# A change to a kernel

A Trainium2 kernel in Tile. Each change is traced through the code before it is run; then its result is given, and at the end why.

## The inputs

From the reference program:

~~~python
D_MODEL = 2048
BATCH = 1
SEQ = 256
DEPTH = 2
CTX_LEN = 256
GRID_W = 64
N_MOD = 6
NORM_EPS = 1e-6
NEG_INF = -1e30
ATTN_HEAD_DIM = 128
ATTN_Q_HEADS = (D_MODEL // 2) // ATTN_HEAD_DIM
ATTN_KV_HEADS = max(1, ATTN_Q_HEADS // 4)
ATTN_GROUP = ATTN_Q_HEADS // ATTN_KV_HEADS
WINDOW = 128
ATTN_BLOCK = 128
ROPE_THETA = 10000.0
GDN_HEAD_DIM = 128
GDN_HEADS = (D_MODEL // 2) // GDN_HEAD_DIM
GDN_CONV = 5
DELTA_CHUNK = 64
N_DIR = 2
FOURIER_GROUPS = 8
FOURIER_GROUP_DIM = D_MODEL // FOURIER_GROUPS
FFN_HIDDEN = -(-(8 * D_MODEL) // (3 * 256)) * 256
ATTN_W = ATTN_Q_HEADS * ATTN_HEAD_DIM
KV_W = ATTN_KV_HEADS * ATTN_HEAD_DIM
GDN_W = GDN_HEADS * GDN_HEAD_DIM
IN_SPLITS = (ATTN_W, KV_W, KV_W, 3 * GDN_W, GDN_W, N_DIR * GDN_HEADS, N_DIR * GDN_HEADS)
IN_WIDTH = sum(IN_SPLITS)
IN_OFFSETS = tuple(int(o) for o in np.cumsum(IN_SPLITS)[:-1])
MIX_WIDTH = ATTN_W + GDN_W
kernel_name = 'hybrid_swa_gdn_fourier_dit_trunk'
~~~

The reference program's inputs, by name, type and shape:

~~~text
x: float32 [1, 256, 2048]
c: float32 [1, 2048]
ctx: float32 [1, 256, 2048]
c_ctx: float32 [2048]
w_ada: float32 [2, 2048, 12288]
b_ada: float32 [2, 12288]
g_pre_mix: float32 [2, 2048]
g_post_mix: float32 [2, 2048]
g_pre_ffn: float32 [2, 2048]
g_post_ffn: float32 [2, 2048]
w_in: float32 [1, 2048, 5664]
w_conv: float32 [1, 5, 3072]
attn_sink: float32 [1, 8]
gdn_a_log: float32 [1, 2, 8]
gdn_dt_bias: float32 [1, 2, 8]
gdn_norm: float32 [1, 128]
w_out_mix: float32 [1, 2048, 2048]
w_fourier: float32 [1, 2048, 2048]
w_gate: float32 [2, 2048, 5632]
w_up: float32 [2, 2048, 5632]
w_down: float32 [2, 5632, 2048]
~~~

## The kernel

This version passes the check below. Parts that the changes do not touch are left out, as marked.

~~~python
import math
from contextlib import ExitStack
import numpy as np
import concourse.bass as bass
import concourse.tile as tile
from concourse import mybir
from concourse._compat import with_exitstack
F32 = mybir.dt.float32
F32R = mybir.dt.float32r
BF16 = mybir.dt.bfloat16
AF = mybir.ActivationFunctionType
ALU = mybir.AluOpType
AX = mybir.AxisListType
P = 128
D = 2048
KC = D // P
SEQ = 256
HID = 5632
NJ = HID // 512
JA = 6
EPS = 1e-6
HD = 128
NEG = -1.0e30
SQ = HD ** -0.5
AHEAD = 1
YS = 1.2
XT = {}
HP0 = 0
NTU = 4
KL = 1
NKO = 6
NKG = 6
NKF = 2
NKD = 1
DY = 2
FAHEAD = 6
YF = 18
ORATE = 4.0
F0RATE = 3.9
FRATE = 0
F1RATE = 10.0
LD1 = 3
LD2 = 4
LD3 = 3
LD4 = 6
YSUB = 3
MAN = False
MAN2 = True
GATE = 0
YEV = 1.3
YSQ = 2.5
YH1 = 2
YH2 = 3
PSPLIT = 0.25
NACT = 2
MSHARE = 1.0
MRATE = 4.3
WHO = 'ddddddddgpgdgpgdgggdgdpggdpggpddgdgdgpddgpddgpddgpdpggpdggpdgpdd'
PRE = (1, 1, 2, 3)
XE = 3
RING0 = '4Ara'
RING = 'roa'
SK_EV = 2
SK_M = 1
SK_P = 2
@with_exitstack
def trunk(ctx: ExitStack, tc: tile.TileContext, a: dict, dbg=None, stop=None):
    nc = tc.nc
    if dbg is None:
        dbg = lambda name, ap: None
    sb = ctx.enter_context(tc.tile_pool(name="sb", bufs=1))
    ps = ctx.enter_context(tc.tile_pool(name="ps", bufs=1, space=bass.MemoryType.PSUM))
    dr = ctx.enter_context(tc.tile_pool(name="dr", bufs=2, space=bass.MemoryType.DRAM))
    uid = [0]
    def T(shape, tag, bufs, dt=F32):
        uid[0] += 1
        return sb.tile(list(shape), dt, tag=tag, bufs=bufs, name=f"{tag}_{uid[0]}")
    def C(shape, name, dt=F32):
        return sb.tile(list(shape), dt, tag=name, bufs=1, name=name)
    def big(shape, dt=F32):
        return T(shape, "S16", 4, dt)
    def t4(shape, dt=F32):
        return T(shape, "T4", 2, dt)
    def kch(shape, dt=F32):
        return T(shape, "KCH", 2, dt)
    def ktok(shape, dt=F32):
        return T(shape, "KTOK", 1, dt)
    def vtok(shape, dt=F32):
        return T(shape, "VTOK", 1, dt)
    def zt(shape, dt=F32):
        return T(shape, "ZT", 4, dt)
    def at(shape, dt=F32):
        return T(shape, "A", 2, dt)
    def qch(shape, dt=F32):
        return T(shape, "QCH", 2, dt)
    def e2(shape, dt=F32):
        return T(shape, "E2", 3, dt)
    def c2(shape, dt=F32):
        return T(shape, "C2", 3, dt)
    def acc():
        uid[0] += 1
        return ps.tile([P, 512], F32, tag="acc", bufs=4, name=f"acc_{uid[0]}")
    def sm():
        uid[0] += 1
        return ps.tile([P, 512], F32, tag="sm", bufs=4, name=f"sm_{uid[0]}")
    clock = [0.0]
    def mm(out, l, r, start, stop):
        clock[0] += max(64, int(np.prod(r.shape[1:]))) * (4 if r.dtype == F32 else 1) / 2400.0
        nc.tensor.matmul(out, l, r, start=start, stop=stop)
    def col(n):
        return T([P, 8], "col", 10)[:, 0:n]
    V = nc.vector
    S = nc.scalar
    def split(hi, lo, src):
        S.activation(hi, src, AF.Copy)
        V.tensor_sub(lo, src, hi.bitcast(F32))
    pace = [0.0, 0.0]
    latest = []
    nload = [0]
    def every(us):
        pace[:] = [us, clock[0] + us]
    held = []
    def in_order(on):
        if held:
            held.pop().__exit__(None, None, None)
        if on:
            held.append(tc.manual_schedule(engines={mybir.EngineType.DVE}))
            held[0].__enter__()
    pool_share = [0, 0]
    ahead = []
    seq = []
    def load_w(src, n=1024):
        if not seq and not ahead:
            return load_w1(src, n)
        while seq and len(ahead) < 1 + AHEAD:
            nxt = seq.pop(0)
            ahead.append(load_w1(*nxt) if isinstance(nxt, tuple) else load_w1(nxt))
        return ahead.pop(0)
    def split_strip(srcs, tags, last):
        n = len(tags) // 2
        return [(s_, 1024, tags[2 * i:2 * i + 2]) if i < n else s_ for i, s_ in enumerate(srcs)] + \
            list(srcs[n:len(srcs) - last])
    def load_w1(src, n=1024, keep=()):
        nload[0] += 1
        raw = T([P, 1024], "araw", 2) if pace[1] and not pace[0] and nload[0] % 5 > 2 else T([P, 1024], "raw", 3)
        nc.sync.dma_start(raw[:, :n], src)
        out = []
        for c in range(0, n, 512):
            w = min(512, n - c)
            if keep:
                both = keep[c // 512]([P, 2, 512], F32R)
                hi, lo = both[:, 0], both[:, 1]
            else:
                hi = T([P, 512], "whi", 4, F32R)
                lo = T([P, 512], "wlo", 4, F32R)
            S.activation(hi[:, :w], raw[:, c:c + w], AF.Copy)
            pool_share[1] += pool_share[0]
            eng = V
            if pool_share[1] >= 1.0:
                pool_share[1] -= 1.0
                eng = nc.gpsimd
            eng.tensor_sub(lo[:, :w], raw[:, c:c + w], hi[:, :w].bitcast(F32))
            out.append((hi, lo))
            latest[:] = [lo]
        return out
    ident = C([P, P], "ident")
    nc.sync.dma_start(ident, a["k_ident"])
    c2c = C([P, KC, 2], "c2c")
    nc.sync.dma_start(c2c, a["c_cols"])
    xt = big([P, 2, D])
    ct = big([P, 2, D])
    identb = C([P, P], "identb", BF16)
    V.tensor_copy(identb, ident)
    ones = C([P, P], "ones")
    nc.gpsimd.memset(ones, 1.0)
    epsc = C([P, 1], "epsc")
    nc.gpsimd.memset(epsc, EPS)
    tri = T([P, 2, P], "K1", 3)
    nc.gpsimd.dma_start(tri, a["k_tri"])
    maskd = []
    for d in range(2):
        m = C([P, P], f"mask{d}", BF16)
        V.tensor_scalar(m, tri[:, d, :], -1.0, -NEG, ALU.add, ALU.mult)
        maskd.append(m)
    selr = C([36, 4, P], "selr", F32R)
    sel32 = T([P, 512], "E2", 3)[0:36].rearrange("p (q f) -> p q f", q=4)
    nc.gpsimd.dma_start(sel32, a["k_sel"])
    V.tensor_copy(selr, sel32)
    rowhl = C([36, 512], "rowhl", F32R)
    V.tensor_scalar_mul(rowhl, sel32.rearrange("p q f -> p (q f)"), 0.0)
    mc = C([P, 2, 6, KC], "mc")
    bada = C([P, 2, 6, KC], "bada")
    nc.gpsimd.dma_start(bada, a["b_ada"])
    gains = C([P, 4, 2, KC], "gains")
    nc.gpsimd.dma_start(gains, a["gains"])
    wconv = C([P, 24, 5], "wconv")
    nc.gpsimd.dma_start(wconv, a["w_conv"])
    off16 = C([P, 32], "off16")
    nc.gpsimd.dma_start(off16, a["k_off16"])
    dy = dr.tile([2, 2, 8, 4, 32, 32], F32, tag="dy", name="dy", bufs=1)
    zero = T([P, 512], "C2", 3)
    nc.gpsimd.memset(zero, 0.0)
    for i in range(2):
        nc.gpsimd.dma_start(dy[i].rearrange("d e b r c -> (d e b) (r c)").rearrange("a (b c) -> (a b) c", b=2), zero)
    smallr = C([P, 3, 16], "smallr")
    nc.gpsimd.dma_start(smallr, a["smallr"].partition_broadcast(P))
    gnorm = C([P, 1], "gnorm")
    nc.gpsimd.dma_start(gnorm, a["gnorm"])
    def bcast_cols(dst, cols):
        n = len(cols)
        for q in range(0, n, 4):
            p = sm()
            m = min(4, n - q)
            for i in range(m):
                mm(p[:, i * P:(i + 1) * P], cols[q + i].to_broadcast([P, P]), ident, True, True)
            S.activation(dst(q, m), p[:, 0:m * P], AF.Copy)
    S.activation(c2c, c2c, AF.Silu)
    cb = C([P, 2, 1024], "cb")
    ccb = [ktok([P, 1024]), vtok([P, 1024])]
    bcast_cols(lambda q, m: cb.rearrange("p h f -> p (h f)")[:, q * P:(q + m) * P],
               [c2c[:, k, 0:1] for k in range(KC)])
    bcast_cols(lambda q, m: ccb[q // 8][:, (q % 8) * P:(q % 8 + m) * P],
               [c2c[:, k, 1:2] for k in range(KC)])
    def ada_dot(w, rows, dst, junk):
        V.scalar_tensor_tensor(out=junk, in0=w, scalar=1.0, in1=rows, op0=ALU.mult,
                               op1=ALU.mult, accum_out=dst)
    def ada_units():
        n = 0
        for l in range(2):
            for m in range(2 if l == 0 else 0, 6):
                ac = T([P, KC, 2], "adaacc", 2)
                for k in range(KC):
                    for h in range(2):
                        raw = T([P, 1024], "araw", 2)
                        if GATE and pace[0]:
                            nc.gpsimd.tensor_copy(raw[:, 0:1], latest[0][:, 0:1].bitcast(F32))
                        nc.sync.dma_start(raw, a["ada_d"][n, h])
                        ada_dot(raw, cb[:, h], ac[:, k, h:h + 1], raw)
                        if k == KC - 1 and h == 1:
                            V.tensor_reduce(out=mc[:, l, m], in_=ac, op=ALU.add, axis=AX.X)
                            V.tensor_tensor(out=mc[:, l, m], in0=mc[:, l, m], in1=bada[:, l, m], op=ALU.add)
                        yield
                    n += 1
    ada_it = ada_units()
    ada_n = [0]
    def bg(n):
        for _ in range(n):
            if ada_n[0] < 320:
                next(ada_it)
                ada_n[0] += 1
    def ada_until(mods):
        bg(max(0, 32 * mods - ada_n[0]))
    def rstd(ssq, n, dim, eng=V):
        r = col(n)
        v = col(n)
        eng.tensor_scalar(v, ssq, 1.0 / dim, EPS, ALU.mult, ALU.add)
        S.activation(r, v, AF.Sqrt)
        V.reciprocal(r, r)
        q = col(n)
        eng.tensor_tensor(out=q, in0=r, in1=r, op=ALU.mult)
        eng.tensor_tensor(out=q, in0=q, in1=v, op=ALU.mult)
        eng.tensor_scalar(q, q, -0.5, 1.5, ALU.mult, ALU.add)
        eng.tensor_tensor(out=r, in0=r, in1=q, op=ALU.mult)
        return r
    def rstd_m2(part, last, dim):
        b, r, v, q = (col(1) for _ in range(4))
        V.tensor_scalar(b, part, 1.0 / dim, EPS, ALU.mult, ALU.add)
        S.activation(r, last, AF.Sqrt, scale=1.0 / dim, bias=b)
        V.tensor_scalar(v, last, 1.0 / dim, b, ALU.mult, ALU.add)
        V.reciprocal(r, r)
        V.scalar_tensor_tensor(out=q, in0=r, scalar=v, in1=r, op0=ALU.mult, op1=ALU.mult)
        V.scalar_tensor_tensor(out=r, in0=q, scalar=-3.0, in1=r, op0=ALU.add, op1=ALU.mult)
        return r
    aacc = T([P, KC, 2, 2, 4], "K1", 3)
    nc.gpsimd.memset(aacc, 0.0)
    zz = C([P, 2, 4, 16], "gz")
    zf = zz.rearrange("p a b c -> p (a b c)")
    mk = zf[:, 0:64].rearrange("p (k m s) -> p k m s", k=KC, m=2)
    sc1 = zf[:, 64:96].rearrange("p (k s) -> p k s", k=KC)
    junk = e2([P, 1024], BF16)
    nraw = [0]
    def ada_half(i):
        k, m, h = i // 4, i // 2 % 2, i % 2
        tag, n = {"a": ("araw", 2), "o": ("OG", 2), "z": ("ZT", 4), "r": ("raw", 3), "k": ("KCH", 2), "4": ("T4", 2), "A": ("A", 2)}[RING0[nraw[0]] if nraw[0] < len(RING0) else RING[nraw[0] % len(RING)]]
        nraw[0] += 1
        raw = T([P, 1024], tag, n)
        nc.sync.dma_start(raw, a["ada_s"][i])
        if WHO[i] == "p":
            p = sm()
            for kk in range(8):
                mm(p[:, 0:2], raw[:, kk * P:(kk + 1) * P], c2c[:, h * 8 + kk, :], kk == 0, kk == 7)
            S.activation(aacc[:, k, m, :, 2 * h], p[:, 0:2], AF.Copy)
            return
        ada_dot(raw, cb[:, h], aacc[:, k, m, 0, 2 * h:2 * h + 1], junk)
        if WHO[i] == "d":
            ada_dot(raw, ccb[h], aacc[:, k, m, 1, 2 * h:2 * h + 1], junk)
            return
        for q in range(2):
            pr = c2([P, 512])
            ql = slice(q * 512, (q + 1) * 512)
            nc.gpsimd.tensor_tensor(out=pr, in0=raw[:, ql], in1=ccb[h][:, ql], op=ALU.mult)
            S.activation(pr, pr, AF.Copy, accum_out=aacc[:, k, m, 1, 2 * h + q:2 * h + q + 1])
    xnT = [f([P, 2, 512]) for f in (t4, t4, at, at, kch, kch, zt, zt)]
    ssq = col(4)
    nst = 0
    dg = c2([P, 2, 2, P])
    def turned(i, src, k2s):
        for k2 in k2s:
            p = sm()
            for kk in range(2):
                for t in range(2):
                    k = 2 * k2 + kk
                    mm(p[:, (2 * kk + t) * P:(2 * kk + t + 1) * P], src[:, t, k * P:(k + 1) * P], dg[:, i, t], True, True)
            dst = xnT[k2][:, :, i * 256:(i + 1) * 256]
            if k2 % XE:
                S.activation(dst, p.rearrange("p (k f) -> p k f", k=2), AF.Copy)
            else:
                V.tensor_copy(dst, p.rearrange("p (k f) -> p k f", k=2))
    for i, (src, name) in enumerate(((ct, "ctx"), (xt, "x"))):
        for t in range(2):
            for _ in range(PRE[2 * i + t]):
                ada_half(nst)
                nst += 1
            nc.sync.dma_start(src[:, t], a[name][t])
            S.activation(zt([P, D], BF16), src[:, t], AF.Square, accum_out=ssq[:, 2 * i + t:2 * i + t + 1])
        r0 = rstd(ssq[:, 2 * i:2 * i + 2], 2, D, (V, nc.gpsimd)[HP0])
        for t in range(2):
            (V, nc.gpsimd)[HP0].tensor_scalar_mul(dg[:, i, t], ident, r0[:, t:t + 1])
        if i == 0:
            turned(0, ct, range(NTU))
    turned(0, ct, range(NTU, KC // 2))
    turned(1, xt, range(KC // 2))
    hT = [[big([P, KC, SEQ], F32R) for _ in range(2)] for _ in range(2)]
    def mm3(out, w, wsl, s, k, first, last, off):
        wh, wl = w
        o = out[:, off:off + 256]
        mm(o, wh[:, wsl], hT[s][0][:, k, :], first, False)
        mm(o, wl[:, wsl], hT[s][0][:, k, :], False, False)
        mm(o, wh[:, wsl], hT[s][1][:, k, :], False, last)
    def mm3w(out, w, wsl, k, first, last):
        mm3(out, w, wsl, 1, k, first, False, 0)
        mm3(out, w, wsl, 0, k, False, last, 256)
    p0 = [acc() for _ in range(4)]
    p0q = sm()
    pab = sm()
    p1 = sm()
    def mod_k(k):
        V.tensor_reduce(out=mk[:, k], in_=aacc[:, k], op=ALU.add, axis=AX.X)
        V.tensor_tensor(out=mk[:, k], in0=mk[:, k], in1=bada[:, 0, 0:2, k:k + 1].to_broadcast([P, 2, 2]), op=ALU.add)
        V.tensor_scalar(sc1[:, k], mk[:, k, 1], 1.0, gains[:, 0, 0, k:k + 1], ALU.add, ALU.mult)
        md = e2([P, 2, 256])
        for s in range(2):
            S.activation(md[:, s], xnT[k // 2][:, k % 2, (1 - s) * 256:(2 - s) * 256], AF.Identity,
                         scale=sc1[:, k, s:s + 1], bias=mk[:, k, 0, s:s + 1])
            S.activation(hT[s][0][:, k], md[:, s], AF.Copy)
            nc.gpsimd.tensor_sub(hT[s][1][:, k], md[:, s], hT[s][0][:, k].bitcast(F32))
    wk = {}
    def proj_k(k):
        w = wk.pop(k)
        for b in range(4):
            mm3w(p0[b], w[0], slice(b * P, (b + 1) * P), k, k == 0, k == KC - 1)
        mm3(p0q, w[1], slice(0, P), 0, k, k == 0, False, 0)
        mm3(p0q, w[1], slice(P, 2 * P), 0, k, False, k == KC - 1, 256)
        mm3w(pab[0:32], w[1], slice(2 * P, 2 * P + 32), k, k == 0, k == KC - 1)
        mm3w(p1, w[1], slice(2 * P + 32, 3 * P + 32), k, k == 0, k == KC - 1)
    for k in range(KC + SK_P):
        while nst < min(64, 4 * k + 4):
            ada_half(nst)
            nst += 1
        if 0 <= k - SK_M < KC:
            mod_k(k - SK_M)
        if 0 <= k - SK_P < KC:
            proj_k(k - SK_P)
        if 0 <= k - SK_P + 1 < KC:
            wk[k - SK_P + 1] = load_w(a["w_g0"][k - SK_P + 1], 928)
    def exp_fine(x, shape):
        n = int(np.prod(shape[1:]))
        names = "a b c"[:2 * len(shape) - 3]
        pat = "p (" + names + ") -> p " + names
        dims = {c: v for c, v in zip("abc", shape[1:])}
        v = lambda t: t[:, 0:n].rearrange(pat, **dims) if len(shape) > 2 else t[:, 0:n]
        y, l = v(T([P, 256], "K1", 3)), v(T([P, 256], "K1", 3))
        S.activation(y, x, AF.Exp)
        V.tensor_scalar_max(l, y, 1e-30)
        S.activation(l, l, AF.Ln)
        V.tensor_tensor(out=l, in0=x, in1=l, op=ALU.subtract)
        V.tensor_scalar(l, l, -1e-3, 1e-3, ALU.max, ALU.min)
        V.scalar_tensor_tensor(out=y, in0=l, scalar=1.0, in1=y, op0=ALU.add, op1=ALU.mult)
        return y
    abT = e2([32, 512])
    S.activation(abT, pab[0:32], AF.Copy)
    pabt = sm()
    for c in range(4):
        nc.tensor.transpose(pabt[:, c * 32:(c + 1) * 32], abT[:, c * P:(c + 1) * P], ident[0:32, 0:32])
    pv = pabt[:, 0:128].rearrange("p (c k) -> p c k", c=4)
    V.tensor_tensor(out=zz[:, 0], in0=pv[:, :, 0:16],
                    in1=smallr[:, 0:1, :].to_broadcast([P, 4, 16]), op=ALU.add)
    V.tensor_scalar_mul(zz[:, 1], pv[:, :, 16:32], -1.0)
    za = T([P, 256], "K1", 3)[:, 0:128].rearrange("p (a b c) -> p a b c", a=2, b=4)
    V.tensor_scalar_mul(za, zz, -1.0)
    V.tensor_tensor(out=za, in0=za, in1=zz, op=ALU.min)
    za = exp_fine(za, [P, 2, 4, 16])
    S.activation(za, za, AF.Ln, bias=1.0)
    V.scalar_tensor_tensor(out=zz, in0=zz, scalar=0.0, in1=za, op0=ALU.max, op1=ALU.add)
    ea = exp_fine(smallr[:, 1, :], [P, 16])
    gg = C([P, 4, 8, 2], "gg")
    V.scalar_tensor_tensor(out=gg.rearrange("p c h d -> p c (h d)"), in0=zz[:, 0], scalar=-1.0,
                           in1=ea.unsqueeze(1).to_broadcast([P, 4, 16]), op0=ALU.mult, op1=ALU.mult)
    gc = C([P, 4, 8, 2], "gc")
    gl = C([P, 4, 8, 2], "gl")
    lbmg = C([P, 4, 8, 2], "lbmg")
    egc = C([P, 4, 8, 2], "egc")
    egl = C([P, 4, 8, 2], "egl")
    tri = T([P, 2, P], "K1", 3)
    nc.gpsimd.dma_start(tri, a["k_tri"])
    pgc = sm()
    for d in range(2):
        gd = T([P, 32], "gd", 2)
        V.tensor_copy(gd.rearrange("p (c h) -> p c h", c=4), gg[:, :, :, d])
        mm(pgc[:, d * 32:(d + 1) * 32], tri[:, d, :], gd, True, True)
        mm(pgc[:, 64 + d * 32:96 + d * 32], ones, gd, True, True)
        V.tensor_copy(gc[:, :, :, d], pgc[:, d * 32:(d + 1) * 32].rearrange("p (c h) -> p c h", c=4))
        V.tensor_copy(gl[:, :, :, d], pgc[:, 64 + d * 32:96 + d * 32].rearrange("p (c h) -> p c h", c=4))
    V.scalar_tensor_tensor(out=lbmg.rearrange("p c h d -> p c (h d)"), in0=zz[:, 1], scalar=-1.0,
                           in1=gc.rearrange("p c h d -> p c (h d)"), op0=ALU.mult, op1=ALU.subtract)
    S.activation(egc, gc, AF.Exp)
    S.activation(egl, gl, AF.Exp)
    def conv_silu(p, blk, dst, n):
        ca = c2([P, n, 256])
        pv = p[:, 0:n * 256].rearrange("p (s t) -> p s t", s=n)
        S.activation(ca, pv, AF.Copy, scale=wconv[:, blk, 2:3])
        for j in (0, 1, 3, 4):
            o = j - 2
            lo, hi = max(0, -o), min(256, 256 - o)
            V.scalar_tensor_tensor(out=ca[:, :, lo:hi], in0=pv[:, :, lo + o:hi + o],
                                   scalar=wconv[:, blk, j:j + 1], in1=ca[:, :, lo:hi],
                                   op0=ALU.mult, op1=ALU.add)
        S.activation(dst, ca.rearrange("p s t -> p (s t)"), AF.Silu)
    ogdn = [None, None]
    heads = {}
    lens = C([P, 4, 2, 6], "lens")
    fins_left = {g: 6 for g in range(4)}
    dK = dr.tile([4, P, 2, 512], F32, tag="dK", name="dK", bufs=1)
    dKt = dr.tile([4, P, 2, 512], F32, tag="dKt", name="dKt", bufs=1)
    dVt = dr.tile([4, P, 2, 512], F32, tag="dVt", name="dVt", bufs=1)
    dQ = dr.tile([4, P, 2, 256], F32, tag="dQ", name="dQ", bufs=1)
    def turn(src, dst):
        p = sm()
        for c in range(4):
            nc.tensor.transpose(p[:, c * P:(c + 1) * P], src[:, c * P:(c + 1) * P], ident)
        S.activation(dst, p, AF.Copy)
        return dst
    def fin_k(g, hh, p, H=None):
        kc = e2([P, 512]) if H is None else H["K"][:, hh]
        conv_silu(p, 8 + 2 * g + hh, kc, 2)
        if H is None:
            S.dma_start(dK[g][:, hh], kc)
        yield YF
        kt = turn(kc, e2([P, 512]) if H is None else H["Kt"][:, hh].rearrange("p c f -> p (c f)"))
        if H is None:
            S.dma_start(dKt[g][:, hh], kt)
        sq = c2([P, 4, HD])
        kv_ = kt.rearrange("p (c f) -> p c f", c=4)
        V.tensor_tensor(out=sq, in0=kv_, in1=kv_, op=ALU.mult)
        V.tensor_reduce(out=lens[:, g, hh, 0:4], in_=sq, op=ALU.add, axis=AX.X)
        fins_left[g] -= 1
    def fin_v(g, hh, p, H=None):
        vc = e2([P, 512]) if H is None else H["V"][:, hh]
        conv_silu(p, 16 + 2 * g + hh, vc, 2)
        yield YF
        if H is None:
            S.dma_start(dVt[g][:, hh], turn(vc, e2([P, 512])))
        else:
            turn(vc, H["Vt"][:, hh].rearrange("p c f -> p (c f)"))
        fins_left[g] -= 1
    def fin_q(g, hh, p, H=None):
        qc = c2([P, 256]) if H is None else H["Q"][:, hh]
        conv_silu(p, 2 * g + hh, qc, 1)
        if H is None:
            S.dma_start(dQ[g][:, hh], qc)
        yield YF
        sq = T([P, 256], "K1", 3)
        V.tensor_tensor(out=sq, in0=qc, in1=qc, op=ALU.mult)
        yield 3
        pq = sm()
        for c in range(2):
            mm(pq[:, c:c + 1], sq[:, c * P:(c + 1) * P], ones[:, 0:1], True, True)
        V.tensor_copy(lens[:, g, hh, 4:6], pq[:, 0:2])
        fins_left[g] -= 1
    todo = []
    done = set()
    def add(gen, name=None):
        todo.append([gen, clock[0], name, 0])
    def step():
        while pace[0] and pace[1] <= clock[0]:
            pace[1] += pace[0]
            bg(1)
        for t in list(todo):
            if t[1] <= clock[0]:
                d = next(t[0], None)
                t[3] += 1
                if d is not None:
                    d += XT.get((t[2], t[3]), 0)
                if d is None:
                    todo.remove(t)
                    done.add(t[2])
                else:
                    t[1] = clock[0] + d * YS
    def drain(name=None):
        if name is not None and name in done:
            return
        while todo and (name is None or name not in done):
            clock[0] = max(clock[0], min(t[1] for t in todo))
            step()
    def gdn_proj(g):
        for fin, base, n in ((fin_k, 8, 2), (fin_v, 16, 2), (fin_q, 0, 1)):
            for hh in range(2):
                if (base + hh, g) == (8, 1):
                    continue
                p = acc()
                for hf in range(2):
                    w = load_w(a["w_gdn"][base + 2 * g + hh, hf])
                    for kk in range(8):
                        k = hf * 8 + kk
                        sl = slice(kk % 4 * P, (kk % 4 + 1) * P)
                        if n == 2:
                            mm3w(p, w[kk // 4], sl, k, k == 0, k == KC - 1)
                        else:
                            mm3(p, w[kk // 4], sl, 0, k, k == 0, k == KC - 1, 0)
                        step()
                add(fin(g, hh, p))
        add(gdn_a(g), f"a{g}")
        add(gdn_b(g), f"b{g}")
    def bl(i, n=32):
        return slice(n * i, n * i + n)
    def gdn_a(g):
        while fins_left[g] or (g > 0 and f"a{g - 1}" not in done) or (g > 1 and f"b{g - 2}" not in done):
            yield 1
        if g == 0:
            K, Q = H["K"], H["Q"]
        else:
            K, Q = kch([P, 2, 512]), qch([P, 2, 256])
# ... lines 543 to 547 left out
        def sc_(*shape):
            n = int(np.prod(shape))
            v = gs[:, off[0]:off[0] + n]
            off[0] += n
            if len(shape) == 2:
                return v.rearrange("p (c h) -> p c h", c=shape[0])
            return v.rearrange("p (c h d) -> p c h d", c=shape[0], h=shape[1])
# ... lines 555 to 570 left out
        V.tensor_tensor(out=so2, in0=nk, in1=rq, op=ALU.mult)
# ... lines 572 to 575 left out
        V.tensor_tensor(out=dvs, in0=B, in1=gl[:, :, hs, :], op=ALU.add)
        S.activation(dvs, dvs, AF.Exp)
        prow = sm()
        for c in range(4):
            nc.tensor.transpose(prow[0:4, c * P:(c + 1) * P], R[:, c].rearrange("p h d -> p (h d)"), ident)
        split(rowhl[0:4], rowhl[32:36], prow[0:4, :])
        yield 3
        Z = [zt([P, 4, 2, P]) for _ in range(2)]
        Zv = [Z[d].rearrange("p c h f -> p (c h) f") for d in range(2)]
        A = at([P, 2, 2, 2, P])
        for hh in range(2):
# ... lines 587 to 594 left out
            for d in range(2):
# ... lines 596 to 600 left out
                E = e2([P, 4, P])
# ... lines 602 to 613 left out
        dz = dr.tile([2, 8, 4, 32, 32], F32, tag="dz", name=f"dz{g}")
        S.dma_start(dz.rearrange("d e b r c -> (b r) (d e) c"), Zc.rearrange("p d e c -> p (d e) c"))
        YZ = t4([P, 4, 16, 16])
# ... lines 617 to 624 left out
        V.tensor_tensor(out=Zc.rearrange("p d e c -> p (d e) c"), in0=Zc.rearrange("p d e c -> p (d e) c"),
                        in1=off16.unsqueeze(1).to_broadcast([P, 16, 32]), op=ALU.mult)
        yield LD2
        Y = Y2[:, 0]
# ... lines 629 to 643 left out
    def gdn_b(g):
        while f"a{g}" not in done or (g > 0 and f"b{g - 1}" not in done):
            yield 1
        H = heads[g]
# ... lines 648 to 650 left out
        YD = t4([P, 2, 2, 8, 32])
# ... lines 652 to 682 left out
        Y64 = T([P, 8, 64], "Y64", 1)
# ... lines 684 to 797 left out
    def proj(warr, npair, lhs, tiles, kept=None, nkeep=0, last=0):
# ... lines 799 to 817 left out
    def lhs_x(k, t):
        return tuple(hT[0][i][:, k, t * P:(t + 1) * P] for i in range(2))
    def lhs_kv(k, t):
        s, u = (1, t) if t < 2 else (0, t - 2)
        return tuple(hT[s][i][:, k, u * P:(u + 1) * P] for i in range(2))
    rope = C([P, 2, 3, 64], "rope")
    nc.gpsimd.dma_start(rope, a["k_rope"])
    def do_rope(dst, src, nh, t):
        sv = src.rearrange("p (h f) -> p h f", f=64)
        dv_ = dst.rearrange("p (h f) -> p h f", f=64)
        tmp = e2([P, nh * 2, 64])
        V.tensor_tensor(out=dv_, in0=sv, in1=rope[:, t, 0:1, :].to_broadcast([P, nh * 2, 64]), op=ALU.mult)
        V.tensor_tensor(out=tmp[:, 0::2], in0=sv[:, 1::2], in1=rope[:, t, 1:2, :].to_broadcast([P, nh, 64]), op=ALU.mult)
        V.tensor_tensor(out=tmp[:, 1::2], in0=sv[:, 0::2], in1=rope[:, t, 2:3, :].to_broadcast([P, nh, 64]), op=ALU.mult)
        V.tensor_tensor(out=dv_, in0=dv_, in1=tmp, op=ALU.add)
    dq = dr.tile([2, P, 4, 256], F32, tag="dq", name="dq", bufs=1)
    dk = dr.tile([P, 2, 4, P], F32, tag="dk", name="dk", bufs=1)
    dvv = dr.tile([P, 4, 256], F32, tag="dv", name="dvv", bufs=1)
    dzs = dr.tile([2, 2, P, 512], F32, tag="dzs", name="dzs", bufs=1)
    def fin_kv(pkv):
        for c in range(4):
# ... lines 839 to 847 left out
            for h in range(2):
                nc.tensor.transpose(p[:, h * P:(h + 1) * P], kr[:, h * P:(h + 1) * P], ident)
            ks = T([P, 2, P], "K1", 3)
            V.tensor_copy(ks.rearrange("p h f -> p (h f)"), p[:, 0:256])
            nc.gpsimd.dma_start(dk[:, :, c], ks)
    def fin_qr(kv, pq_):
        for t in range(2):
            qr = c2([P, 512])
            do_rope(qr, pq_[t], 4, t)
            yield 4
            p = sm()
            for h in range(4):
                nc.tensor.transpose(p[:, h * P:(h + 1) * P], qr[:, h * P:(h + 1) * P], ident)
            qs = c2([P, 4, P])
            S.activation(qs.rearrange("p h f -> p (h f)"), p, AF.Copy)
            nc.gpsimd.dma_start(dq[kv][:, :, t * P:(t + 1) * P], qs)
    def fin_z(hf, pz):
        for t in range(2):
            zs = c2([P, 512])
            S.activation(zs, pz[t], AF.Silu)
            nc.gpsimd.dma_start(dzs[hf, t], zs)
        yield 1
    att = {}
    def attend(kv):
        for hp in range(2):
# ... lines 873 to 881 left out
            for i in range(2):
                h = kv * 4 + hp * 2 + i
                for t in range(2):
# ... lines 885 to 900 left out
                    for c in range(4):
                        nc.tensor.transpose(p[:, c * P:(c + 1) * P], pr[:, c * P:(c + 1) * P], ident)
                    PT = e2([P, 4, P])
                    S.activation(PT.rearrange("p c f -> p (c f)"), p, AF.Copy)
# ... lines 905 to 910 left out
    H = dict(K=kch([P, 2, 512]), Kt=ktok([P, 2, 4, HD]), Vt=vtok([P, 2, 4, HD]), Q=qch([P, 2, 256]), V=zt([P, 2, 512]))
# ... lines 912 to 932 left out
    def attend_later(kv):
        while not {"b2", "kv", f"q{kv}"} <= done:
            yield 1
        if not att:
            att["kT"] = zt([P, 2, 512])
            nc.gpsimd.dma_start(att["kT"], dk.rearrange("p h c f -> p h (c f)"))
            att["V"] = zt([P, 4, 256])
            nc.gpsimd.dma_start(att["V"], dvv)
        yield from attend(kv)
# ... lines 942 to 947 left out
    for hf in range(2):
        zs = zt([P, 2, 4, HD])
        sz = col(8)
        for t in range(2):
# ... lines 952 to 955 left out
            V.tensor_reduce(out=sz[:, t * 4:t * 4 + 4], in_=sq, op=ALU.add, axis=AX.X)
        rz = rstd(sz, 8, HD)
        for t in range(2):
            for h in range(4):
                V.scalar_tensor_tensor(out=zs[:, t, h], in0=ogdn[t][:, hf * 4 + h], scalar=rz[:, t * 4 + h:t * 4 + h + 1],
                                       in1=zs[:, t, h], op0=ALU.mult, op1=ALU.mult)
        for hp in range(2):
            p = sm()
            for i in range(2):
                for t in range(2):
                    nc.tensor.transpose(p[:, i * 256 + t * P:i * 256 + t * P + P], zs[:, t, hp * 2 + i], ident)
            h = 8 + hf * 4 + hp * 2
            hi = mrg[0][:, h:h + 2].rearrange("p h f -> p (h f)")
# ... lines 969 to 976 left out
    def make_row(gate, gain):
        gcol = T([P, KC], "gcol", 1)
        V.scalar_tensor_tensor(out=gcol, in0=gate, scalar=-0.5, in1=gain, op0=ALU.mult, op1=ALU.mult)
        rows = [T([P, 1024], "OG", 2) for _ in range(2)]
        bcast_cols(lambda q, m: rows[q // 8][:, (q % 8) * P:(q % 8 + m) * P], [gcol[:, k:k + 1] for k in range(KC)])
        return rows
    def evac_y(t, p, y, ssy, n, add_, rows):
        dst = y[:, t, n * 512:(n + 1) * 512]
        if ssy is None:
            S.activation(dst, p, AF.Copy)
            return
        src = p
        if add_:
            V.tensor_tensor(out=dst, in0=p, in1=dst, op=ALU.add)
            src = dst
        S.activation(T([P, 512], "K1", 3, BF16), src, AF.Square, accum_out=ssy[:, t, n:n + 1])
        V.tensor_tensor(out=dst, in0=src, in1=rows[n // 2][:, (n % 2) * 512:(n % 2) * 512 + 512], op=ALU.mult)
    def fin_y(pt, *args):
        yield YEV
        for t, p in pt.items():
            evac_y(t, p, *args)
            yield 0.7
    def out_proj(warr, npair, lhs, y, rows, add_, x, mods, nkeep, emit=None):
        ssy = T([P, 2, 4], "ssy", 2)
        dg = T([P, 4, P], "St", 1)
        def tail(t, p):
            s1 = col(1)
# ... lines 1004 to 1021 left out
            r = rstd_m2(s1, sq[:, 2:3], D)
            V.tensor_scalar(dg[:, t], ident, r, -0.5, ALU.mult, ALU.mult)
            yield 0.5
        for n in range(3):
# ... lines 1026 to 1036 left out
        for n in range(3):
            done.discard(f"y{n}")
        return dg
    def pre_norm(x, dg, l, m, gain):
        sc = T([P, KC], "psc", 1)
        V.scalar_tensor_tensor(out=sc, in0=mc[:, l, m + 1], scalar=1.0, in1=gain, op0=ALU.add, op1=ALU.mult)
        hi, lo = big([P, KC, SEQ], F32R), big([P, KC, SEQ], F32R)
        def piece(t):
# ... lines 1045 to 1047 left out
            for k4 in range(KC // 4):
                p = sm()
                for i in range(4):
                    k = k4 * 4 + i
                    mm(p[:, i * P:(i + 1) * P], x[:, t, k * P:(k + 1) * P], dg[:, t], True, True)
                md = e2([P, 4, P])
                for i in range(4):
                    k = k4 * 4 + i
                    scale, shift, src = sc[:, k:k + 1], mc[:, l, m, k:k + 1], p[:, i * P:(i + 1) * P]
                    if i < NACT:
                        S.activation(md[:, i], src, AF.Identity, scale=scale, bias=shift)
                    else:
                        V.tensor_scalar(md[:, i], src, scale, shift, ALU.mult, ALU.add)
                ks = slice(k4 * 4, k4 * 4 + 4)
                S.activation(hi[:, ks, ts_], md, AF.Copy)
# ... lines 1063 to 1065 left out
        def hsl(k, t):
            while made[t][1] < min(KC, (k // 4 + 2) * 4):
                next(made[t][0])
                made[t][1] += 4
            return hi[:, k, t * P:(t + 1) * P], lo[:, k, t * P:(t + 1) * P]
        return hsl
    def ffn(l, x, dg, y, rows_of, us, emit=None):
        hsl = pre_norm(x, dg, l, 3, gains[:, 2, l])
        def fin_hid(sg, pu, hh, hl):
            yield YH1
# ... lines 1076 to 1079 left out
            for t in range(2):
                p = sm()
                for i in range(4):
                    nc.tensor.transpose(p[:, i * P:(i + 1) * P], hv[t][:, i * P:(i + 1) * P], ident)
                pv = p.rearrange("p (i f) -> p i f", i=4)
                S.activation(hh[:, :, t * P:(t + 1) * P], pv, AF.Copy)
# ... lines 1086 to 1107 left out
            def lhs_h(k, t):
                drain(f"hid{js[k // 4]}")
                return tuple(hid[k // 4][i][:, k % 4, t * P:(t + 1) * P] for i in range(2))
# ... lines 1111 to 1128 left out
    def plan_out(warr, npair, nkeep, first):
        seq.extend(warr(n)[q] for n in range(3) for q in range(npair))
        seq.extend(split_strip([warr(3)[q] for q in range(npair)], free[first:first + 2 * nkeep], KL))
    plan_out(lambda n: a["w_out"][n], 8, NKO, 0)
    for l in range(2):
# ... lines 1134 to 1141 left out
        plan_out(lambda n: a["w_dn"][l, n, 2 * JA:], 2 * (NJ - JA), NKD, 10)
    dg = out_proj(lambda n: a["w_out"][n], 8, lhs_m, yb, rows, False, xr, 3, NKO)
    dbg("x1", xr)
    if stop == "x1":
        return
    dft = []
    def load_dft():
        while f"hid{NJ - 2}" not in done:
            yield 1
        raws = [qch([P, 516]), qch([P, 512]), T([P, 512], "Zc", 1)]
        for i, src in enumerate((a["k_dft_d"], a["k_dft_l"][:, 0], a["k_dft_l"][:, 1])):
            nc.sync.dma_start(raws[i], src.rearrange("p k n -> p (k n)"))
        while f"hid{NJ - 1}" not in done:
            yield 1
# ... lines 1156 to 1164 left out
    def rows_0():
        ada_until(4)
        return make_row(mc[:, 0, 5], gains[:, 3, 0])
    add(load_dft(), "dft")
    dg = ffn(0, xr, dg, yb, rows_0, F0RATE)
    dbg("x2", xr)
    if stop == "x2":
        return
    hsl = pre_norm(xr, dg, 1, 0, gains[:, 0, 1])
    drain("dft")
    DD, CL, SL, NS = ([t.rearrange("p (k n) -> p k n", k=2) for t in dft[2 * i:2 * i + 2]] for i in range(4))
# ... lines 1176 to 1178 left out
    def over_d(g, t):
# ... lines 1180 to 1189 left out
        for kc in range(2):
            src = hsl(2 * g + kc, t)
            for x_, y_ in three:
                mm(p[:, 0:258], src[x_], DD[y_][:, kc, :], i == 0, i == 5)
                i += 1
        split(*dst, p[:, 0:258])
# ... lines 1196 to 1225 left out
    lhs_f = lambda k, t: tuple(yt[k // 4][i][:, k % 4, t * P:(t + 1) * P] for i in range(2))
    dg = out_proj(lambda n: a["w_four"][n], 8, lhs_f, yb, rows, False, xr, 9, NKF)
    dbg("x3", xr)
    if stop == "x3":
        return
    def rows_1():
        ada_until(10)
        return make_row(mc[:, 1, 5], gains[:, 3, 1])
    ffn(1, xr, dg, yb, rows_1, F1RATE, emit=lambda t, sl: nc.sync.dma_start(a["out"][t][:, sl], xr[:, t, sl]))
    drain()
def consts():
# ... lines 1237 to 1251 left out
    cols = np.tile(np.arange(64), SEQ // 64)
# ... lines 1253 to 1259 left out
    C_, S_ = np.cos(ph), np.sin(ph)
# ... lines 1261 to 1269 left out
def prep(inp):
# ... lines 1271 to 1282 left out
    sl = []
    for i, f in enumerate(WHO):
        blk = wa[0, i % 2 * 1024:(i % 2 + 1) * 1024, i // 2 % 2, i // 4]
        sl.append(blk.reshape(8, P, P).transpose(1, 0, 2).reshape(P, 1024) if f == "p" else blk.T)
# ... lines 1287 to 1306 left out
    def nk(wm, nn):
        kk = wm.shape[0] // 256
        return c(wm.reshape(kk, 2, P, nn, 512).transpose(3, 0, 2, 1, 4).reshape(nn, kk, P, 1024))
# ... lines 1310 to 1316 left out
_INS = ['x', 'c', 'ctx', 'c_ctx', 'w_ada', 'b_ada', 'g_pre_mix', 'g_post_mix', 'g_pre_ffn', 'g_post_ffn',
        'w_in', 'w_conv', 'attn_sink', 'gdn_a_log', 'gdn_dt_bias', 'gdn_norm', 'w_out_mix', 'w_fourier',
        'w_gate', 'w_up', 'w_down']
def kernel(**inputs):
# ... lines 1321 to 1325 left out
    for n, v in arrays.items():
        a[n] = nc.dram_tensor(f"in_{n}", v.shape, mybir.dt.from_np(v.dtype), kind="ExternalInput").ap()
    a["out"] = nc.dram_tensor("out", (2, P, D), F32, kind="ExternalOutput").ap()
# ... lines 1329 to 1333 left out
~~~

## The check

Each version is built for the chip and then run in the instruction-level simulator with its race detector on. The run must end, and the outputs must be finite and agree with the reference within bounds. A version can fail by a data race, a semaphore race, a deadlock, NaN or inf, wrong values, a read of memory that it has not written, or a refusal by the build. The simulator fills memory that was never written with NaN and refuses most reads of bytes that still belong to an earlier tile. Tile gives a tile its slot at its first write; tiles of one tag take their slots in the order in which the code first writes them, while other ready work may be reordered; a deadlock over slots is found when the kernel is built.

## Change 1, to the kernel above

~~~diff
--- before.py
+++ after.py
@@ -25,8 +25,6 @@
 AHEAD = 1
 YS = 1.2
 XT = {}
-HP0 = 0
-NTU = 4
 KL = 1
 NKO = 6
 NKG = 6
@@ -55,11 +53,11 @@
 NACT = 2
 MSHARE = 1.0
 MRATE = 4.3
-WHO = 'ddddddddgpgdgpgdgggdgdpggdpggpddgdgdgpddgpddgpddgpdpggpdggpdgpdd'
-PRE = (1, 1, 2, 3)
+WHO = 'ddddddddgpgdgpgdgggdgdpggdpggpdddpgdgpddgpddgpddgpdpggpdggpdgpdd'
+PRE = (1, 2, 2, 3)
 XE = 3
-RING0 = '4Ara'
-RING = 'roa'
+RING0 = 'oAakzrraoz'
+RING = 'rozza'
 SK_EV = 2
 SK_M = 1
 SK_P = 2
@@ -250,17 +248,17 @@
                 ada_n[0] += 1
     def ada_until(mods):
         bg(max(0, 32 * mods - ada_n[0]))
-    def rstd(ssq, n, dim, eng=V):
+    def rstd(ssq, n, dim):
         r = col(n)
         v = col(n)
-        eng.tensor_scalar(v, ssq, 1.0 / dim, EPS, ALU.mult, ALU.add)
+        V.tensor_scalar(v, ssq, 1.0 / dim, EPS, ALU.mult, ALU.add)
         S.activation(r, v, AF.Sqrt)
         V.reciprocal(r, r)
         q = col(n)
-        eng.tensor_tensor(out=q, in0=r, in1=r, op=ALU.mult)
-        eng.tensor_tensor(out=q, in0=q, in1=v, op=ALU.mult)
-        eng.tensor_scalar(q, q, -0.5, 1.5, ALU.mult, ALU.add)
-        eng.tensor_tensor(out=r, in0=r, in1=q, op=ALU.mult)
+        V.tensor_tensor(out=q, in0=r, in1=r, op=ALU.mult)
+        V.tensor_tensor(out=q, in0=q, in1=v, op=ALU.mult)
+        V.tensor_scalar(q, q, -0.5, 1.5, ALU.mult, ALU.add)
+        V.tensor_tensor(out=r, in0=r, in1=q, op=ALU.mult)
         return r
     def rstd_m2(part, last, dim):
         b, r, v, q = (col(1) for _ in range(4))
@@ -304,8 +302,8 @@
     ssq = col(4)
     nst = 0
     dg = c2([P, 2, 2, P])
-    def turned(i, src, k2s):
-        for k2 in k2s:
+    def turned(i, src):
+        for k2 in range(KC // 2):
             p = sm()
             for kk in range(2):
                 for t in range(2):
@@ -323,13 +321,11 @@
                 nst += 1
             nc.sync.dma_start(src[:, t], a[name][t])
             S.activation(zt([P, D], BF16), src[:, t], AF.Square, accum_out=ssq[:, 2 * i + t:2 * i + t + 1])
-        r0 = rstd(ssq[:, 2 * i:2 * i + 2], 2, D, (V, nc.gpsimd)[HP0])
+        r0 = rstd(ssq[:, 2 * i:2 * i + 2], 2, D)
         for t in range(2):
-            (V, nc.gpsimd)[HP0].tensor_scalar_mul(dg[:, i, t], ident, r0[:, t:t + 1])
-        if i == 0:
-            turned(0, ct, range(NTU))
-    turned(0, ct, range(NTU, KC // 2))
-    turned(1, xt, range(KC // 2))
+            V.tensor_scalar_mul(dg[:, i, t], ident, r0[:, t:t + 1])
+    turned(0, ct)
+    turned(1, xt)
     hT = [[big([P, KC, SEQ], F32R) for _ in range(2)] for _ in range(2)]
     def mm3(out, w, wsl, s, k, first, last, off):
         wh, wl = w
~~~

### Trace

1. The diff, hunk by hunk.
 - The constants `HP0` and `NTU` go.
 - `WHO` is rewritten. In groups of eight, only the fifth group differs: `gdgdgpdd` becomes `dpgdgpdd`. Index 32 goes g→d and index 33 goes d→p. The length stays 64.
 - `PRE` goes from (1,1,2,3) to (1,2,2,3), so 8 halves are issued before the loop instead of 7.
 - `RING0` becomes `oAakzrraoz` and `RING` becomes `rozza`. Touched tags: OG, A, araw, KCH, ZT, raw.
 - `rstd` loses `eng`; four tensor ops are now fixed on `V`.
 - `turned` loses `k2s` and always runs 8 trips, using `sm` PSUM tiles, `dg` and `xnT`.
 - Both `turned` calls now follow the i loop, and the `dg` scaling is on `V`.

2. `rstd` and the names. With `HP0 = 0`, `(V, nc.gpsimd)[HP0]` was already `V`, so the emitted engines are identical. The printed later call, `rstd(sz, 8, HD)`, passes no engine. No printed line still reads `HP0` or `NTU`. Some lines of `attend`, `proj` and others are left out, and nothing is assumed about them.

3. Ring keys and shapes. The dictionary has a, o, z, r, k, 4, A; every letter in the new strings is a key. Each raw tile is [P,1024] fp32, which is 4096 bytes. ZT already holds `zt([P, D], BF16)` (4096 bytes) and [P,2,512] fp32 (4096). KCH and A hold [P,2,512] fp32 (4096). OG holds [P,1024] rows. No slot grows. The buffer counts 2, 2, 2, 2, 4, 3 equal those of the helper functions, so no tag gains a slot and no space total changes.

4. First trips of the ring. Half 0 takes OG, then `ct` t=0 and a ZT square. Halves 1 (A) and 2 (araw) come next, then `ct` t=1 and its square. Halves 3 (KCH) and 4 (ZT) precede `xt` t=0 and its square. Halves 5 (raw), 6 (raw) and 7 (araw) precede `xt` t=1 and its square. All eight are `d`: each raw tile is read by two `ada_dot` calls into `junk`, or in place of nothing else, and dies there. ZT has seen five short-lived tiles with 4 slots. Each one's last use comes before any later request that needs its slot.

5. Does `xnT` find its slots? Its tiles are named before `turned`, but a slot is given at the first write. That is in `turned(0, ct)`, after all eight halves. The A tile of half 1 and the KCH tile of half 3 have finished by their dots, so `xnT[2..5]` get both slots of each tag. `xnT[6]` and `xnT[7]` take two of four ZT slots. T4 is no longer used by a raw tile, so `xnT[0..1]` take it freely. That closes it.

6. Main loop, with ZT half occupied. `xnT[6]` is read until `mod_k(13)` and `xnT[7]` until `mod_k(15)`. Half 8 is `o` and half 9 is `z`. From 10 on, n%5 gives 10 raw, 11 OG, 12 ZT, 13 ZT, 14 araw. Middle: 32 ZT, 33 ZT, 34 araw. Last: 60 raw, 61 OG, 62 ZT, 63 ZT. Letters A and k never return, so the fully occupied A and KCH tags are not asked again.
 Could ZT requests block behind the two long holders? Two slots remain, and each raw tile is released by work listed before the next ZT request but one. This needs slots taken from whichever are free rather than in strict rotation. The code itself exhibits that: `p0q`, `pab`, `p1` hold three `sm` slots through the loop while many `p` halves reuse the fourth, in the kernel that passes. ZT is the same pattern with two slots to spare.

7. Tiles after the loop. `H["V"]` is a `zt` tile, `H["K"]` a `kch` tile and `H["Q"]` a `qch` tile. They are created after the loop, so their first writes follow half 63, when `mod_k(15)` has read the last `xnT`. `ogdn` starts as `[None, None]` and is filled later. The order per tag is monotone.

8. Loop counts with `nst` = 8. k=0: limit 4, none. k=1: limit 8, none; `mod_k(0)` needs halves 0..3, done. k=2: halves 8..11; `mod_k(1)` needs 4..7, done. k=9: `mod_k(8)` needs 32..35, issued at k=8. k=15 issues 60..63; `mod_k(15)` runs at k=16. Every `aacc` column is written before its reduce.

9. Changed halves 32 and 33 (k=8, m=0, h=0 and 1). Half 32 `d` writes s=0 and s=1 at column 0. Column 1 of s=1, formerly the second g partial, keeps the `memset` zero. Half 33 `p` writes `aacc[:, 8, 0, :, 2]` for both s from `p[:, 0:2]`; column 3 stays zero. Is the DRAM layout still right? `prep` picks by the same string: `if f == "p" else blk.T`. For p, column block kk holds input rows kk·128+p on partition p, which matches `raw[:, kk * P:(kk + 1) * P]` against `c2c[:, h * 8 + kk, :]`. h=1 selects rows 1024..2047 and c2c columns 8..15. The eight matmuls form one group with `kk == 0` starting it, in the fourth `sm` slot, a bank of its own, and a ScalarE copy drains it. The values agree with the dot form to rounding.

10. `turned` moved. Does delaying it clash with S16, C2 or col? S16 holds `xt` and `ct`; the four `hT` tiles are first written in `mod_k(0)` at k=1, after both `turned` calls. `dg` is one C2 tile; no `g` half occurs before index 8, so C2 sees no pressure meanwhile. Its [:, 0] and [:, 1] parts are each written before their reads. col uses ssq plus 3+3, seven of 10. Each `turned` trip fills 4×128 columns of one bank and evacuates into the same halves of `xnT` as before: i·256 to i·256+256. `mod_k` reads s=0 at 256..512 (x) and s=1 at 0..256 (ctx), unchanged.

11. Build-time clock. One more `p` half adds 8·64·4/2400, about 0.85 to `clock[0]`. Could that reorder generators in `step` harmfully? Later pacing may shift by a step. The producers are still gated by names in `done` and by `fins_left`, and `bg` is topped up by `ada_until`. Part of those bodies (`gdn_a`, `attend`, `fin_kv`) is left out. The shift is small, but this is a residual risk rather than a finding.

12. Weighing. No race and no unwritten read was found. The riskiest new access is the repeated ZT load in the loop beside `xnT[6]` and `xnT[7]`. It is closed by the two remaining slots and the immediate last reads in `ada_dot(raw, ...)`. The forecast is that the version passes.

Verdict before the run: it passes the check (chance of passing: 91 in 100).

### Result

The version passed the check.

## Why change 1 passed

A near version deadlocked:

~~~text
DeadlockException: Deadlock detected!
Tile Y64_698_4784 (needed by I-4785, InstMemset from kernel.py::679) is waiting for a slot of tag 'Y64' of pool 'sb' (bufs=1); all of that tag's slots are held by Y64_513_3334.
Tile T4_415_2477 (needed by I-2478, InstMemset from kernel.py::614) is waiting for a slot of tag 'T4' of pool 'sb' (bufs=2); all of that tag's slots are held by T4_18_161, T4_19_162.
Tile KCH_44_249 (needed by I-250, InstDMACopy from kernel.py::285) is waiting for a slot of tag 'KCH' of pool 'sb' (bufs=2); all of that tag's slots are held by KCH_22_165, KCH_23_166.
[cut]
~~~

From that version to this one:

~~~diff
--- before.py
+++ after.py
@@ -325,5 +325,6 @@
         for t in range(2):
             V.tensor_scalar_mul(dg[:, i, t], ident, r0[:, t:t + 1])
-        turned(i, src)
+    turned(0, ct)
+    turned(1, xt)
     hT = [[big([P, KC, SEQ], F32R) for _ in range(2)] for _ in range(2)]
     def mm3(out, w, wsl, s, k, first, last, off):
~~~

The easiest place to break is half 3. `RING0[3]` is `k`, so its raw tile takes a KCH slot, and `xnT[4]` and `xnT[5]` need the two KCH slots until `mod_k(9)` and `mod_k(11)`. PRE places half 3 in the i=1 pass, before `xt` t=0.

In the near version `turned(i, src)` ran inside the loop. `turned(0, ct)` therefore first-wrote KCH_22 and KCH_23 (xnT[4], xnT[5]) before half 3 was issued. The message shows KCH_44_249, needed by an InstDMACopy (likely the `ada_s` load of half 3), waiting on exactly those two. They are freed only after `mod_k(8)` to `mod_k(11)`. Those need later halves, whose `ada_dot` writes into the one `junk` tile likely queue behind half 3's. The cycle closes. The T4 and Y64 waits are likely downstream: T4_18 and T4_19 are xnT[0] and xnT[1].

Here `turned(0, ct)` and `turned(1, xt)` stand after the loop, so all eight preloaded halves have written their slots first, and A and `k` never return in `RING`. The deciding rule is stated with the check: a slot is given at first write, in code order per tag.

The kernel before the change was protected otherwise: no `k` in its rings, and only `range(NTU)`, the T4 and A tiles, turned early.

On a chip. No chip run of this version is shown, and a pass in the simulator leaves that open.

The trace in hindsight. The forecast was right. Step 5 decided it: slots come at the first write, in `turned(0, ct)`, after half 3's KCH tile has finished. Step 12 ranks the ZT loads as riskiest, and its closing words, "the immediate last reads in `ada_dot(raw, ...)`", are false for halves 9 and 13: WHO is `p` there, so `mm` reads the tile. For half 12, a `g`, the last reader is the Pool `tensor_tensor`. The slots are still released. Step 1 miscounts `rstd`: five ops move from `eng` to `V` in the diff (two `tensor_scalar`, three `tensor_tensor`), not four; since `eng` was already `V`, nothing follows from it. The other counts hold, the 0.85 of clock included. Step 11 rested partly on left-out bodies; the pass settles that doubt, and the ZT doubt of step 6, for the build and simulator only.

To carry over. When a change adds a tag to a load ring or moves the first write of long-lived tiles, list per tag whether each short-lived load is issued before those tiles fill every slot, and whether their release depends on that load.
